# A change to a kernel

A Trainium2 kernel in raw Bass. Each change is traced through the code before it is run; then its result is given, and at the end why.

## The inputs

From the reference program:

~~~python
D_MODEL = 2048
BATCH = 1
SEQ = 512
DEPTH = 1
CHUNK = 64
N_MEM = 256
RMS_EPS = 1e-5
NEG_INF = -1e30
A_HEAD_DIM = 64
A_WIDTH = D_MODEL // 4
A_HEADS = A_WIDTH // A_HEAD_DIM
A_PREV_CHUNKS = 8
A_MAX_REL = 128
B_HEAD_DIM = 64
B_WIDTH = D_MODEL // 2
B_HEADS = B_WIDTH // B_HEAD_DIM
B_LORA_W = 64
B_LORA_A = 64
B_LORA_V = 32
B_LORA_G = 160
B_GN_EPS = 64e-5
C_HEAD_DIM = 64
C_WIDTH = D_MODEL // 4
C_HEADS = C_WIDTH // C_HEAD_DIM
C_KV_HEADS = 2
C_KV_WIDTH = C_KV_HEADS * C_HEAD_DIM
C_WINDOW = 128
C_PREV_CHUNKS = C_WINDOW // CHUNK - 1
T5_BUCKETS = 32
T5_MAX_DIST = 128
MIX_WIDTH = A_WIDTH + B_WIDTH + C_WIDTH
X_HEADS = 4
X_HEAD_DIM = 128
X_WIDTH = X_HEADS * X_HEAD_DIM
D_FF = 4 * D_MODEL
B_SHIFT_SIZES = (B_WIDTH, B_WIDTH, B_WIDTH, B_LORA_W, B_LORA_A, B_LORA_G)
B_SHIFT_WIDTH = sum(B_SHIFT_SIZES)
B_SHIFT_SPLITS = [int(i) for i in np.cumsum(B_SHIFT_SIZES)[:-1]]
B_OFF = 3 * A_WIDTH
C_OFF = B_OFF + B_SHIFT_WIDTH
~~~

The reference program's inputs, by name, type and shape:

~~~text
x: float32 [1, 512, 2048]
mem: float32 [1, 256, 2048]
norm_mix: float32 [1, 2048]
w_in: float32 [1, 2048, 5664]
w_vres_down: float32 [0, 2048, 32]
w_out: float32 [1, 2048, 2048]
a_rel_bias: float32 [1, 257, 8]
rwkv_mu: float32 [1, 3360]
rwkv_mu_vres: float32 [0, 32]
rwkv_w0: float32 [1, 1024]
rwkv_w_up: float32 [1, 64, 1024]
rwkv_a0: float32 [1, 1024]
rwkv_a_up: float32 [1, 64, 1024]
rwkv_v0: float32 [0, 1024]
rwkv_v_up: float32 [0, 32, 1024]
rwkv_g_up: float32 [1, 160, 1024]
rwkv_k_k: float32 [1, 1024]
rwkv_k_a: float32 [1, 1024]
rwkv_r_k: float32 [1, 16, 64]
rwkv_ln_w: float32 [1, 1024]
rwkv_ln_b: float32 [1, 1024]
c_sinks: float32 [1, 8]
t5_bias: float32 [32, 8]
norm_x: float32 [1, 2048]
norm_mem: float32 [1, 2048]
x_wq: float32 [1, 2048, 512]
x_wk: float32 [1, 2048, 512]
x_wv: float32 [1, 2048, 512]
x_wo: float32 [1, 512, 2048]
norm_mlp: float32 [1, 2048]
mlp_w1: float32 [1, 2048, 8192]
mlp_w2: float32 [1, 8192, 2048]
norm_final: float32 [2048]
~~~

## The kernel

This version passes the check below. Parts that the changes do not touch are left out, as marked.

~~~python
from contextlib import ExitStack
import numpy as np
import concourse.bass as bass
from concourse import mybir
F32 = mybir.dt.float32
F32R = mybir.dt.float32r
ALU = mybir.AluOpType
ACT = mybir.ActivationFunctionType
P = 128
SEQ, D, N_MEM, D_FF = 512, 2048, 256, 8192
TT = SEQ // P
KT = D // P
# ... lines 13 to 18 left out
UNITS = 8
RAW = 4
LORA_W, PAIR_W, REST_W = 288, 384, 512
SPL_IN, SPL = 3, 2
SPLIT_W = max(SPL_IN * 2 * PAIR_W, SPL * 2 * REST_W)
# ... lines 24 to 26 left out
G_IN = G_A + A_TILES // 3
G_XK, G_XV = G_IN, G_IN + 1
G_WR, G_WA = G_IN + 2, G_IN + 4
G_XQ, G_XO, G_MLP = G_IN + 6, G_IN + 7, G_IN + 8
# ... lines 31 to 33 left out
FT = D_FF // MLP_CHUNKS // P
FOLD = 7
RMS_EPS, GN_EPS = 1e-5, 64e-5
LOGW = float(np.exp(-0.5))
MASKED = -1e30
# ... lines 39 to 44 stand in the diff
B = 32
def hybrid_layer(nc, x, x_turned, mem_turned, gains, w_lora, w_pairs, w_rest, w_down, pair_prm, fin_prm, gup_tail, lora_mu,
                 a_line, c_line, sinks, norm_final, out):
    top = ExitStack()
    with top:
        def alloc(stack):
            return lambda name, shape, dt=F32: stack.enter_context(nc.sbuf_tensor(name, shape, dt))
# ... lines 52 to 54 left out
        act_hi = sb("act_hi", [P, KT, SEQ], F32R)
        act_lo = sb("act_lo", [P, KT, SEQ], F32R)
        w_raw = sb("w_raw", [P, RAW, 2 * REST_W])
        w_hi = sb("w_hi", [P, SPLIT_W], F32R)
        w_lo = sb("w_lo", [P, SPLIT_W], F32R)
        ident = sb("ident", [P, P])
# ... lines 61 to 64 left out
        rms = sb("rms", [P, 8])
        rq = sb("rq", [P, 8, TT])
        ps = top.enter_context(nc.psum_tensor("ps", [P, 8, 512], F32))
# ... lines 68 to 126 left out
        mid_hi = s3("mid_hi", [P, 8, SEQ], F32R)
        mid_lo = s3("mid_lo", [P, 8, SEQ], F32R)
# ... lines 129 to 133 left out
        xk_t, xv_t = s3("xk_t", [P, 4, N_MEM]), s3("xv_t", [P, 4, N_MEM])
# ... lines 135 to 145 left out
        xq_t = s6("xq_t", [P, 4, SEQ])
        xv_tok = s6("xv_tok", [P, 2, 512])
        x_zero = s6("x_zero", [P, N_MEM])
        x_s, x_p, x_pT = s6("x_s", [P, 2, N_MEM]), s6("x_p", [P, 4, N_MEM]), s6("x_pT", [P, 2, N_MEM])
# ... lines 150 to 174 left out
        HALF = (slice(0, L), slice(L, P))
# ... lines 176 to 184 left out
        def bank(b):
            return ps[:, b, :]
# ... lines 187 to 198 left out
        def in_slot(buf, n):
            first = n % SPL_IN * 2 * PAIR_W
            return buf[:, first:first + width_of("lora" if n < UNITS else "pair")]
        def rest_slot(buf, u):
            return buf[:, u % SPL * 2 * REST_W:(u % SPL + 1) * 2 * REST_W]
# ... lines 204 to 212 left out
        S_XK, S_XV, S_WR, S_WA, S_XQ, S_XO, S_MLP = 0, 1, 2, 6, 10, 11, 15
        RWKV_KT = list(range(4, 12))
        ATT_KT = [0, 1, 2, 3, 12, 13, 14, 15]
        def tiles_of(buf):
            return lambda kt: buf[:, kt, :]
        def cross_in(act, mid):
            def tile(kt):
                if kt < 8:
# ... lines 221 to 227 stand in the diff
        A11, A12, A21, A22, S1, S2, S4 = range(7)
        M1, M2, M6, M5 = (A11, B11, True, 0, 0), (A12, B21, True, 0, 0), (S2, BT, False, 0, 1), (S1, B11, True, 1, 1)
        M7, M3, M4 = (A21, B12, False, 1, 1), (S4, B22, False, 0, 1), (A22, B21, False, 1, 0)
        PRODUCTS = ((M1, M2, M6, M5, M7, M3, M4), (M1, M2, M6, M5, M7, M4, M3))
# ... lines 232 to 239 left out
        def low_of(a):
            return (first_lo, 0) if a == A11 else (sum_lo, a)
        def quarter(buf, slot):
            return buf[:, slot, :, :].rearrange("p k n -> p (k n)")
# ... lines 244 to 250 stand in the diff
        def a_window(i):
            return 0, P * (i + 1)
        def c_window(i):
            return (0, P) if i == 0 else (P * (i - 1), 2 * P)
# ... lines 255 to 266 left out
        def _(sp):
            def unit(n_wait, slot, dst_w, src):
                if n_wait is not None:
                    sp.wait_ge(s["w_split"], n_wait)
# ... lines 271 to 324 left out
            sp.wait_ge(s["w_used"], UNITS * G_MLP)
# ... lines 326 to 339 left out
            sp.wait_ge(s["out_stored"], 16 * TT)
        @block.gpsimd
        def _(pool):
# ... lines 343 to 352 left out
            pool.sem_inc(s["zeroed"], 1)
# ... lines 354 to 470 left out
        def _(act):
            def copy(dst, src, scale=1.0):
                return nc.scalar.activation(dst, src, ACT.Copy, scale=scale)
            def hi(slot, landed, dst, used):
                act.wait_ge(w_landed[slot], 16 * landed)
                if used is not None:
                    act.wait_ge(s["w_used"], used)
                copy(dst, w_raw[:, slot, 0:dst.shape[-1]]).then_inc(s["w_hi_done"], 1)
            def hi_in(n):
                hi(n % RAW, n // RAW + 1, in_slot(w_hi, n), n - SPL_IN + 1 if n >= SPL_IN else None)
            def hi_next(g, u, last=False):
                g, u = (g, u + 1) if u + 1 < UNITS else (g + 1, 0)
                if not last:
                    hi(u % RAW, 2 * g + u // RAW + 1, rest_slot(w_hi, u), UNITS * g + u - SPL + 1)
# ... lines 485 to 487 left out
            def root(k, tiles):
                act.sem_inc(s["ssq_act"], 1)
                act.wait_ge(s["ms_ready"], k - 1)
                nc.scalar.activation(rms[:, 4:4 + tiles], rms[:, 0:tiles], ACT.Sqrt).then_inc(s["rms_sqrt"], 1)
            def load_tables(func):
                nc.scalar.activation(tiny[:, :], ident[:, 0:1], func)
                act.drain()
            def set_squares(sidx, nb):
                junk = relu_t if sidx < S_MLP else b_raw
                for t in range(TT):
                    act.wait_ge(s["bank_evac"], 4 * sidx + t + 1)
                    square_sum(t, nb, h[:, t, nb * 512:(nb + 1) * 512], junk[:, t % 2, 0:SEQ])
            def gained_hi(kt, gidx, dst, src):
                copy(dst[:, kt, :], src[:, kt, :], scale=gain[:, gidx, kt:kt + 1]).then_inc(s["norm_hi"], 1)
# ... lines 502 to 505 left out
            def squared(j, kt, dst, src):
                if kt >= 4:
                    act.wait_ge(s["sum_ready"], KT * j + kt - 3)
                nc.scalar.activation(dst[:, kt % 4, :], src[:, kt, :], ACT.Square).then_inc(s["sq_ready"], 1)
            def row_root(j, row):
                act.wait_ge(s["row_mean"], j + 1)
                nc.scalar.activation(row, row, ACT.Sqrt).then_inc(s["row_root"], 1)
            def turned_hi(k, nb, gidx, tile):
                for kt in range(4 * nb, 4 * nb + 4):
                    act.wait_ge(s["tr_mm"], KT * (k - 2) + kt + 1)
                    copy(tile(kt), bank(turn_bank(k, kt)), scale=gain[:, gidx, kt:kt + 1]).then_inc(s["norm_hi"], 1)
            act.wait_ge(s["zeroed"], 1)
# ... lines 518 to 527 left out
            def position(p, g):
# ... lines 529 to 553 left out
                if p == 3 and elem:
                    act.wait_ge(s["vtok_mm"], q + 1)
                    copy(v_tok[par][:, :], bank(3)).then_inc(s["vtok_ev"], 1)
                if p == 4 and elem:
                    act.wait_ge(s["cum_ready"], q + 1)
                    nc.scalar.activation(g_pad[:, :, 1:1 + L], chunks(cs), ACT.Exp, scale=-LOGW).then_inc(s["g_ready"], 1)
                    nc.scalar.activation(g_inv[:, :], cs[:, :], ACT.Exp, scale=LOGW).then_inc(s["g_ready"], 1)
                if p == 5 and fin:
                    act.wait_ge(s["gate_mm"], f + 1)
                    copy(gs[:, :], bank(5)).then_inc(s["gate_ev"], 1)
                if p == 6 and elem:
                    act.wait_ge(s["ss_max"], q + 1)
                    nc.scalar.activation(pad[1][:, 1:1 + SEQ], pad[1][:, 1:1 + SEQ], ACT.Sqrt).then_inc(s["ss_sqrt"], 1)
                if p == 7 and fin:
                    act.wait_ge(s["var_eps"], f + 1)
                    nc.scalar.activation(ysq[:, :], ysq[:, :], ACT.Sqrt).then_inc(s["var_sqrt"], 1)
                if p == 7 and elem:
                    load_tables(ACT.Exp)
                if p == 9 and elem:
                    act.wait_ge(s["ktok_mm"], q + 1)
                    copy(k_tok[par][:, :], bank(3)).then_inc(s["ktok_ev"], 1)
                if p == 13 and elem:
                    act.wait_ge(s["btok_mm"], q + 1)
                    copy(b_tok[par][:, :], bank(3)).then_inc(s["btok_ev"], 1)
                if p == 22 and elem:
                    act.wait_ge(s["turned"], T_PER_PAIR * (q + 1))
                    for k in range(4):
                        rows, first = block_rows(k), k % 2 * B
# ... lines 582 to 588 left out
            for g in range(G_IN):
                _, (c, chain), (f, fin) = stages(g)
                if fin:
# ... lines 592 to 594 left out
                    copy(yc[:, :], bank(7)).then_inc(s["y_ev"], 1)
                for u in range(UNITS):
# ... lines 597 to 610 left out
                    if chain:
                        act.wait_ge(s["z_mm"], NC * c + u + 1)
                        copy(z_s[:, :], ps[:, 6, 0:L]).then_inc(s["z_ev"], 1)
                    position(3 * u, g)
                    if chain:
                        act.wait_ge(s["u_mm"], NC * c + u + 1)
                        copy(u_s[:, :], ps[:, 6, L:2 * L]).then_inc(s["u_ev"], 1)
# ... lines 618 to 620 left out
            def att_turned(n, half):
# ... lines 622 to 625 left out
                copy(att_pT[:, half, 0:keys], ps[:, 6, 0:keys]).then_inc(s["pT_ev"], 1)
# ... lines 627 to 635 left out
            def att_step(st):
# ... lines 637 to 642 left out
                if n >= 0 and n % 4 == 3:
                    t = n // 4
                    act.wait_ge(s["o_mm"], n + 1)
                    copy(act_hi[:, t if t < 4 else t + 8, :], bank(7)).then_inc(s["o_hi"], 1)
            act.wait_ge(s["sink_in"], 16)
            for g in range(G_XK, G_XQ):
                for u in range(UNITS):
# ... lines 650 to 653 left out
                    if v < TT:
                        act.wait_ge(s["vt_mm"], v + 1)
                        copy(vt[:, v, :], ps[:, 6:8, :].rearrange("p a b -> p (a b)")[:, 0:640]).then_inc(s["vt_ev"], 1)
                    if 4 <= v < 4 + PAIRS:
                        act.wait_ge(s["y_landed"], 16 * PAIRS)
                        copy(act_hi[:, v, :], y_in[:, v - 4, :]).then_inc(s["y_hi"], 1)
                    for st in att_steps(v) if g < G_WA else ():
                        att_step(st)
                    if g >= G_WA and u % 4 == 0 and v > UNITS * (G_WA - G_XK):
                        nb = (v - UNITS * (G_WA - G_XK)) // 4 - 1
# ... lines 664 to 683 stand in the diff
                    if n >= 4:
                        act.wait_ge(s["xpT_mm"], n - 3)
                    nc.scalar.activation(x_p[:, n % 4, :], x_s[:, n % 2, :], ACT.Exp, bias=x_c[:, n % 4, 1:2],
                                         scale=rq[:, 0, n % 4:n % 4 + 1],
                                         accum_out=x_c[:, n % 4, 2:3]).then_inc(s["xp_exp"], 1)
                n = st - 2
                if 0 <= n < 16:
# ... lines 691 to 703 stand in the diff
                    turned_hi(3, u // 2 - 1, 3, tiles_of(act_hi))
            def up_hi(c, u):
                g = G_MLP + c
                hi(u % RAW, 2 * g + u // RAW + 1, rest_slot(w_hi, u), UNITS * g + u - SPL + 1)
            def op_hi(c, n):
# ... lines 709 to 715 left out
                copy(b_hi[:, n % 2, :], b_raw[:, b, :]).then_inc(s["op_hi"], 1)
            def mid_squares(c, last=False):
# ... lines 718 to 725 left out
                if last:
                    act.wait_ge(s["raw_done"], 4 * c + 2)
                    copy(quarter(sum_hi, A21), quarter(sums, A21)).then_inc(s["mh_done"], 1)
# ... lines 729 to 733 left out
            def sum_his(c):
                for i, a in ((2, S2), (1, S1), (3, A21), (4, S4)):
                    act.wait_ge(s["s_ready"], 4 * c + i)
                    copy(quarter(sum_hi, a), quarter(sums, a)).then_inc(s["mh_done"], 1)
# ... lines 738 to 763 left out
            for u in range(UNITS):
                if u + 2 < UNITS - 1:
                    up_hi(MLP_CHUNKS, u + 2)
                if u == UNITS - 4:
                    act.wait_ge(w_landed[3], 16 * (2 * G_LAST + 2))
                    act.wait_ge(s["op_used"], op_used_at(MLP_CHUNKS - 2, 13))
                    copy(b_hi[:, 0, :], w_raw[:, 3, :]).then_inc(s["w_hi_done"], 1)
# ... lines 771 to 774 left out
            for t in range(TT):
                act.wait_ge(s["bank_evac"], 4 * (S_MLP + 3) + t + 1)
# ... lines 777 to 779 left out
                nc.scalar.activation(rms[:, 4 + t:5 + t], rms[:, t:t + 1], ACT.Sqrt).then_inc(s["rms_sqrt"], 1)
                act.wait_ge(s["last_root"], t + 1)
                copy(h[:, t, 0:3 * 512], h[:, t, 0:3 * 512], scale=rms[:, t:t + 1]).then_inc(s["out_scaled"], 1)
        @block.vector
        def _(dve):
            V = nc.vector
            def lo(n, slot, dst, high):
                dve.wait_ge(s["w_hi_done"], n + 1)
                V.tensor_tensor(dst, w_raw[:, slot, 0:dst.shape[-1]], high.bitcast(F32),
                                ALU.subtract).then_inc(s["w_split"], 1)
            def lo_in(n):
                lo(n, n % RAW, in_slot(w_lo, n), in_slot(w_hi, n))
            def lo_next(g, u, last=False):
                g, u = (g, u + 1) if u + 1 < UNITS else (g + 1, 0)
                if not last:
                    lo(UNITS * g + u, u % RAW, rest_slot(w_lo, u), rest_slot(w_hi, u))
# ... lines 796 to 799 left out
            def inverse_rms(k, tiles, parts):
                dve.wait_ge(s["ssq_act"], k - 1)
                V.tensor_reduce(rms[:, 0:tiles], ssq[:, 0:tiles, 0:parts], axis=mybir.AxisListType.X, op=ALU.add)
                dve.drain()
                V.tensor_scalar(rms[:, 0:tiles], rms[:, 0:tiles], 1.0 / D, RMS_EPS, ALU.mult, ALU.add).then_inc(s["ms_ready"], 1)
                dve.wait_ge(s["rms_sqrt"], k - 1)
                V.reciprocal(rms[:, 0:tiles], rms[:, 4:4 + tiles])
                dve.drain()
            def summed(j, kt, total, sq):
                dve.wait_ge(s["sq_ready"], KT * j + kt + 1)
                if kt == 0:
                    V.tensor_copy(total, sq[:, 0, :]).then_inc(s["sum_ready"], 1)
                else:
                    dve.wait_ge(s["sum_ready"], KT * j + kt)
# ... lines 814 to 820 left out
            def gained_lo(k, kt, gidx, dst_hi, dst_lo, src):
                dve.wait_ge(s["norm_hi"], KT * k + kt + 1)
                V.scalar_tensor_tensor(dst_lo[:, kt, :], src[:, kt, :], gain[:, gidx, kt:kt + 1],
                                       dst_hi[:, kt, :].bitcast(F32), ALU.mult, ALU.subtract).then_inc(s["norm_lo"], 1)
# ... lines 825 to 828 left out
            def turned_lo(k, nb, gidx, tile_hi, tile_lo):
                for kt in range(4 * nb, 4 * nb + 4):
                    dve.wait_ge(s["norm_hi"], KT * k + kt + 1)
                    V.scalar_tensor_tensor(tile_lo(kt), bank(turn_bank(k, kt)), gain[:, gidx, kt:kt + 1],
                                           tile_hi(kt).bitcast(F32), ALU.mult, ALU.subtract).then_inc(s["norm_lo"], 1)
            dve.wait_ge(s["gain_in"], 16)
            dve.wait_ge(s["zeroed"], 1)
# ... lines 836 to 854 left out
            def position(p, g):
# ... lines 856 to 885 left out
                if p == 5 and elem:
                    dve.wait_ge(s["ss_mm"], q + 1)
                    V.tensor_scalar(T2, bank(4), 1e-24, None, ALU.max).then_inc(s["ss_max"], 1)
                if p == 5 and fin:
                    dve.wait_ge(s["var_mm"], f + 1)
                    V.tensor_scalar(ysq[:, :], bank(3), GN_EPS, None, ALU.add).then_inc(s["var_eps"], 1)
# ... lines 892 to 918 left out
                if p == 10 and elem:
# ... lines 920 to 922 left out
                    V.tensor_tensor(bonv[q % 3][:, :], bank(5), vv[:, :], ALU.mult).then_inc(s["bon_ev"], 1)
# ... lines 924 to 958 left out
            def evacuate(g, m):
                if m < 2:
                    dve.wait_ge(s["in_done"], 2 * g + m + 1)
                else:
                    dve.wait_ge(s["w_used"], UNITS * (g + 1))
# ... lines 964 to 1067 left out
            def add_set(units, par, nb, seams=None):
                if seams is None:
                    dve.wait_ge(s["w_used"], units)
                for t in range(TT):
                    if seams is not None and t < 3:
                        dve.wait_ge(s["seam"], seams + t + 1)
                    elif seams is not None:
                        dve.wait_ge(s["w_used"], units)
                    dst = h[:, t, nb * 512:(nb + 1) * 512]
                    V.tensor_tensor(dst, dst, bank(4 * par + t), ALU.add).then_inc(s["bank_evac"], 1)
            def scaled_by_row(units, dst):
                dve.wait_ge(s["w_used"], units)
# ... lines 1080 to 1089 stand in the diff
                    v = UNITS * (g - G_XK) + u
                    todo = att_steps(v) if g < G_WA else []
                    for st in todo:
# ... lines 1093 to 1098 stand in the diff
                        lo_next(g, u)
                    if v == 2:
                        row_mean(1, mem_row, 5, N_MEM)
                        inverse_row(1, mem_row)
                    if 4 <= v < 4 + PAIRS:
                        dve.wait_ge(s["y_hi"], v - 3)
                        V.tensor_tensor(act_lo[:, v, :], y_in[:, v - 4, :], act_hi[:, v, :].bitcast(F32),
                                        ALU.subtract).then_inc(s["y_lo"], 1)
                    if g < G_WR and u == UNITS - 1:
# ... lines 1108 to 1130 stand in the diff
                    if n >= 2:
                        dve.wait_ge(s["xp_exp"], n - 1)
                    V.tensor_tensor_reduce(out=x_s[:, n % 2, :], in0=ps[:, n % 2, 0:N_MEM], in1=x_zero[:, :],
                                           scale=1.0, scalar=-3e38, op0=ALU.add, op1=ALU.max,
                                           accum_out=x_c[:, n % 4, 0:1]).then_inc(s["xs_max"], 1)
                    dve.wait_ge(s["xs_max"], n + 1)
                    V.tensor_scalar(x_c[:, n % 4, 1:2], x_c[:, n % 4, 0:1], rq[:, 0, n % 4:n % 4 + 1], -1.0,
                                    ALU.mult, ALU.mult).then_inc(s["xs_neg"], 1)
                n = st - 1
                if 0 <= n < 16:
                    dve.wait_ge(s["xp_exp"], n + 1)
                    V.reciprocal(x_c[:, n % 4, 0:1], x_c[:, n % 4, 2:3])
                    dve.drain()
                    V.tensor_scalar(x_p[:, n % 4, :], x_p[:, n % 4, :], x_c[:, n % 4, 0:1], None,
                                    ALU.mult).then_inc(s["xp_ready"], 1)
# ... lines 1146 to 1155 stand in the diff
                    add_set(UNITS * G_XO + u + 1, (S_XO + u // 2) % 2, u // 2)
            def up_lo(c, u):
                lo(UNITS * (G_MLP + c) + u, u % RAW, rest_slot(w_lo, u), rest_slot(w_hi, u))
            def op_lo(c, n):
                dve.wait_ge(s["op_hi"], 14 * c + n + 1)
# ... lines 1161 to 1189 left out
            def op_add(c, n):
# ... lines 1191 to 1194 left out
                for t in range(2):
                    dst = h[:, 2 * i + t, cols]
                    V.tensor_tensor(dst, dst, bank(2 * SET_OF[n] + t), ALU.add).then_inc(s["op_evac"], 1)
            def rectified(c, m):
                if m < 3:
                    dve.wait_ge(s["f_done"], 3 * c + m + 1)
                else:
                    dve.wait_ge(s["w_used"], UNITS * (G_MLP + c + 1))
# ... lines 1203 to 1250 left out
            for u in range(UNITS):
# ... lines 1252 to 1254 left out
                if u == 2:
# ... lines 1256 to 1258 left out
                    last.then_inc(s["rq_ready"], 1)
                if u == 5:
                    dve.wait_ge(s["row_mm"], 3)
                    V.tensor_copy(inv_row, bank(0)).then_inc(s["op_evac"], 2)
# ... lines 1263 to 1270 left out
            for u in range(UNITS):
# ... lines 1272 to 1275 left out
                nb = u // 2
                if u % 2 == 0 and u:
                    dve.wait_ge(s["gout_in"], 16)
                    dve.wait_ge(s["squares_done"], nb)
# ... lines 1280 to 1284 left out
            def finish(t):
# ... lines 1286 to 1289 left out
                V.tensor_scalar(rms[:, one], rms[:, one], 1.0 / D, RMS_EPS, ALU.mult, ALU.add).then_inc(s["ms_ready"], 1)
                dve.wait_ge(s["rms_sqrt"], t + 3)
                V.reciprocal(rms[:, one], rms[:, 4 + t:5 + t]).then_inc(s["last_root"], 1)
# ... lines 1293 to 1295 left out
            for t in range(TT):
                dve.wait_ge(s["last_done"], t + 1)
                dst = h[:, t, 3 * 512:]
                V.tensor_tensor(dst, dst, bank(4 * ((S_MLP + 3) % 2) + t), ALU.add).then_inc(s["bank_evac"], 1)
                if t:
                    finish(t - 1)
            finish(TT - 1)
        @block.tensor
        def _(pe):
            mm = nc.tensor.matmul
            def split_mm(dst, a_hi, a_lo, b_hi, b_lo, start, stop, again=False):
                mm(dst, a_hi, b_hi, start=start, stop=False, skip_group_check=again)
                mm(dst, a_hi, b_lo, start=False, stop=False, skip_group_check=again)
                return mm(dst, a_lo, b_hi, start=False, stop=stop, skip_group_check=again)
            def row_of_sums(j, total, b, n):
                pe.wait_ge(s["ones_set"], 1)
                pe.wait_ge(s["sum_ready"], KT * (j + 1))
# ... lines 1313 to 1318 stand in the diff
                last.then_inc(s["tr_mm"], 1)
            def both(dst, lhsT, rhs, start, stop):
                for hf in HALF:
                    last = mm(dst[hf], lhsT[hf], rhs[hf], start=start, stop=stop)
# ... lines 1323 to 1331 left out
            def diagonal_grams(b, lhsT, rhs):
                for c in range(NC):
                    for k in (0, 2, 1, 3):
                        hf, cols = HALF[k // 2], block_cols(c, k)
# ... lines 1336 to 1365 left out
            def position(p, g):
# ... lines 1367 to 1370 left out
                if p == 0 and elem:
# ... lines 1372 to 1376 left out
                    mm(bank(4), prm[0:L, N_PRM:], lora[0:L, 0, :], start=True, stop=True).then_inc(s["zw_mm"], 1)
                    mm(bank(5), prm[L:P, N_PRM:], lora[L:P, 0, :], start=True, stop=True).then_inc(s["za_mm"], 1)
# ... lines 1379 to 1383 left out
                if p == 4 and elem:
                    pe.wait_ge(s["sq_k"], q + 1)
                    pe.wait_ge(s["zw_ev"], q + 1)
                    mm(bank(4), ones2[:, :], T1, start=True, stop=True).then_inc(s["ss_mm"], 1)
                if p == 5 and fin:
# ... lines 1389 to 1394 left out
                    mm(bank(3), mean2[:, :], ysq[:, :], start=True, stop=True).then_inc(s["var_mm"], 1)
                    pe.wait_ge(s["fprm_in"], 32 * (f + 1))
                    mm(bank(5), fprm[:, 2:2 + P], lora[:, 1, :], start=True, stop=False)
                    mm(bank(5), gup2[96:P, :], lora[96:P, 2, :], start=False, stop=True).then_inc(s["gate_mm"], 1)
                if p == 8 and elem:
# ... lines 1400 to 1403 left out
                    mm(bank(5), ones2[:, :], T1, start=True, stop=True).then_inc(s["bon_mm"], 1)
# ... lines 1405 to 1480 left out
            for g in range(G_IN):
                _, (c, chain), _ = stages(g)
                cols = (0, P, 160) if g == 0 else (0, P, 2 * P)
                for u in range(UNITS):
                    pe.wait_ge(s["w_split"], UNITS * g + u + 1)
                    wh = in_slot(w_hi, UNITS * g + u).rearrange("p (c n) -> p c n", c=2)
                    wl = in_slot(w_lo, UNITS * g + u).rearrange("p (c n) -> p c n", c=2)
# ... lines 1488 to 1490 left out
                    if g == 0:
                        pe.wait_ge(s["norm_lo"], 2 * u + 2 if u else 1)
                    for third in range(3):
# ... lines 1494 to 1500 left out
                        for k, m in combos[2 * third:2 * third + 2]:
                            kt = 2 * u + k
                            if g == 0 and kt == 1:
                                pe.wait_ge(s["norm_lo"], 2)
# ... lines 1505 to 1511 left out
                    last.then_inc(s["w_used"], 1)
            v_src = [att_pT[:, 0, :]] + [pad[i][:, 1:1 + SEQ] for i in range(3)] + [att_pT[:, 1, :]]
            def v_tiles(kb):
                if kb:
                    pe.wait_ge(s["vt_ev"], kb)
# ... lines 1517 to 1520 left out
            def att_scores(n):
                kind, t, i, key0, keys = unit_of(n)
                if n == 0:
                    pe.wait_ge(s["vt_ev"], TT)
# ... lines 1525 to 1541 left out
            def att_out(n):
# ... lines 1543 to 1546 left out
                nb = keys // P
# ... lines 1548 to 1560 left out
            def rest_unit(n, u, stationary, a_hi, a_lo, kts, cols, par, first, last_kt, reused, side=None, turned_out=None,
                          by_bank=False):
                pe.wait_ge(s["w_split"], n + 1)
                wh = rest_slot(w_hi, u).rearrange("p (c n) -> p c n", c=2)
                wl = rest_slot(w_lo, u).rearrange("p (c n) -> p c n", c=2)
                combos = [(k, m) for m in range(4) for k in range(2)] if by_bank else [(k, m) for k in range(2) for m in range(4)]
                for i, (k, m) in enumerate(combos):
                    kt = kts[k]
                    if side is not None:
                        side(i)
                    mp = slice(m * P, (m + 1) * P)
                    if kt == first and reused is not None:
                        pe.wait_ge(s["bank_evac"], 4 * reused + m + 1)
                    if kt == first and turned_out is not None:
                        pe.wait_ge(s["norm_lo"], turned_out + m + 1)
                    start, stop = kt == first, kt == last_kt
                    if stationary == "w":
                        last = split_mm(ps[:, 4 * par + m, 0:cols], wh[:, k, mp], wl[:, k, mp],
                                        a_hi(kt), a_lo(kt), start, stop)
                    else:
                        last = split_mm(bank(4 * par + m), a_hi(kt)[:, mp], a_lo(kt)[:, mp], wh[:, k, :], wl[:, k, :],
                                        start, stop)
                    if by_bank and stop and m < 3:
                        last.then_inc(s["seam"], 1)
                last.then_inc(s["w_used"], 1)
            pe.wait_ge(s["norm_lo"], 2 * KT)
# ... lines 1587 to 1589 left out
            for g in range(G_XK, G_XQ):
                for u in range(UNITS):
                    v = UNITS * (g - G_XK) + u
                    todo = att_steps(v) if g < G_WA else []
                    turned_nb = (v - UNITS * (G_WA - G_XK)) // 4 - 1 if g >= G_WA and u % 4 == 1 else -1
                    def side(i):
                        if v == 0 and i < 3:
                            pe.wait_ge(s["in_evac"], 3 * (G_IN - 1) + i + 1)
                        if v == 2 and i == 0:
                            row_of_sums(1, mem_sum, 5, N_MEM)
                        if v < TT and i == 4:
                            v_tiles(v)
                        if turned_nb >= 0 and i % 2 == 0:
                            turn_h(2, 4 * turned_nb + i // 2)
                        if len(todo) == 1 and i % 2 == 1:
                            att_part(todo[0], i // 2)
                        elif len(todo) == 2:
                            att_part(todo[i // 4], i % 4)
                    n = UNITS * g + u
                    if g < G_WR:
                        rest_unit(n, u, "w", tiles_of(mem_hi), tiles_of(mem_lo), (2 * u, 2 * u + 1), N_MEM, 0, 0, KT - 1,
                                  S_XK if g == G_XV else None, side)
                        continue
                    kts = RWKV_KT if g < G_WA else ATT_KT
                    nb = (v - 2 * UNITS) // 4 % 4
                    sidx = (S_WR if g < G_WA else S_WA) + nb
                    if g == G_WR and u == 0:
                        pe.wait_ge(s["y_lo"], PAIRS)
                    if g == G_WA and u < 4:
                        pe.wait_ge(s["o_lo"], 2 * u + 2)
                    reused = sidx - 1 if sidx <= S_WA else None if sidx == S_WA + 1 else sidx - 2
                    k0 = 2 * (u % 4)
                    rest_unit(n, u, "a", tiles_of(act_hi), tiles_of(act_lo), kts[k0:k0 + 2], 512,
# ... lines 1623 to 1646 stand in the diff
                       start=True, stop=True).then_inc(s["xs_mm"], 1)
# ... lines 1648 to 1677 stand in the diff
                if opening:
                    pe.wait_ge(s["norm_lo"], 3 * KT + 2 * u + 2)
                wh = rest_slot(w_hi, u).rearrange("p (c n) -> p c n", c=2)
                wl = rest_slot(w_lo, u).rearrange("p (c n) -> p c n", c=2)
                combos = [(k, m) for k in range(2) for m in range(FT)]
                if u == UNITS - 1 or u == 0 and not opening:
                    combos = [(k, m) for m in range(FT) for k in range(2)]
                for i, (k, m) in enumerate(combos):
                    kt, mp = 2 * u + k, slice(m * P, (m + 1) * P)
                    if opening and u == 1 and i < 4:
                        turn_h(3, 12 + i)
                    if opening and u == 4 and i == 0:
                        pe.wait_ge(s["ones_set"], 2)
                        pe.wait_ge(s["rq_ready"], 2)
                        pe.wait_ge(s["norm_lo"], 4 * KT)
                        mm(bank(0), one_t[:, :], inv_row, start=True, stop=True).then_inc(s["row_mm"], 1)
                    if kt == 0 and opening:
                        pe.wait_ge(s["bank_evac"], 4 * (S_MLP - 2) + m + 1)
                        pe.wait_ge(s["norm_lo"], 3 * KT + 8 + m + 1)
# ... lines 1697 to 1702 left out
                last.then_inc(s["w_used"], 1)
# ... lines 1704 to 1726 left out
            def whole_product(u, t, k):
# ... lines 1728 to 1730 left out
                wh, wl = (b_hi[:, 0, :], b_lo[:, 0, :]) if u == UNITS - 1 else (rest_slot(w_hi, u), rest_slot(w_lo, u))
                wh, wl = wh.rearrange("p (c n) -> p c n", c=2), wl.rearrange("p (c n) -> p c n", c=2)
# ... lines 1733 to 1742 left out
            for u in range(UNITS - 2):
                pe.wait_ge(s["w_split"], n + u + 1)
                pe.wait_ge(s["ml_done"], 7 * (MLP_CHUNKS - 1) + 2 * (u % 2) + 2)
                for k in range(2):
                    for t in range(TT):
# ... lines 1748 to 1751 left out
                        if u == 4 and k == 0:
                            pe.wait_ge(s["bank_evac"], 4 * S_MLP + t + 1)
                        last = whole_product(u, t, k)
                last.then_inc(s["w_used"], 1)
            pe.wait_ge(s["w_split"], n + UNITS)
            for t in range(TT):
                pe.wait_ge(s["bank_evac"], 4 * (S_MLP + 1) + t + 1)
# ... lines 1759 to 1762 left out
def kernel(x, mem, norm_mix, w_in, w_vres_down, w_out, a_rel_bias, rwkv_mu, rwkv_mu_vres, rwkv_w0, rwkv_w_up, rwkv_a0,
           rwkv_a_up, rwkv_v0, rwkv_v_up, rwkv_g_up, rwkv_k_k, rwkv_k_a, rwkv_r_k, rwkv_ln_w, rwkv_ln_b, c_sinks,
           t5_bias, norm_x, norm_mem, x_wq, x_wk, x_wv, x_wo, norm_mlp, mlp_w1, mlp_w2, norm_final):
    import math
    import concourse.bacc as _bacc
    from concourse.bass_utils import run_bass_kernel_spmd as _run
    def units(w):
        rows, cols = w.shape
# ... lines 1771 to 1776 stand in the diff
    c_off = b_off + 3 * b_w + LORA_W
    pair_of = [np.concatenate([wi[:, b_off + j * b_w + p * P:b_off + j * b_w + (p + 1) * P] for j in range(3)], axis=1)
               for p in range(PAIRS)]
    q_cols = np.concatenate([np.arange(hd * L, (hd + 1) * L) for t in range(4) for hd in (t, 4 + t)])
    w_c = np.concatenate([wi[:, c_off + q_cols], wi[:, c_off + 512:c_off + 768]], axis=1)
    w_lora = units(wi[:, b_off + 3 * b_w:c_off])
    w_pairs = np.concatenate(by_columns(w_c, PAIR_W) + [units(w) for w in pair_of] + by_columns(wi[:, 0:b_off], PAIR_W))
    wo_p = np.concatenate([wo[0:1536], wo[1536 + q_cols]])
    w1, w2 = arr(mlp_w1)[0], arr(mlp_w2)[0]
    mlp, down = [], []
    for c in range(MLP_CHUNKS):
        f = slice(c * FT * P, (c + 1) * FT * P)
        mlp += by_columns(w1[:, f], REST_W)
        if c == MLP_CHUNKS - 1:
            mlp += by_columns(w2[f], REST_W)
            continue
        for half in range(2):
            for i in range(2):
                for j in range(2):
# ... lines 1796 to 1802 stand in the diff
    mu = arr(rwkv_mu)[0]
    vecs = [mu[0:1024], mu[1024:2048], mu[2048:3072], arr(rwkv_w0)[0], arr(rwkv_a0)[0], arr(rwkv_k_k)[0],
            arr(rwkv_k_a)[0], arr(rwkv_r_k)[0].reshape(-1)]
    prm = np.stack([v.reshape(PAIRS, P) for v in vecs], axis=2)
    wa_up = np.concatenate([arr(rwkv_w_up)[0], arr(rwkv_a_up)[0]], axis=0).reshape(P, PAIRS, P).transpose(1, 0, 2)
    g_up = arr(rwkv_g_up)[0].reshape(160, PAIRS, P).transpose(1, 0, 2)
    fin = np.stack([arr(rwkv_ln_w)[0].reshape(PAIRS, P), arr(rwkv_ln_b)[0].reshape(PAIRS, P)], axis=2)
    mul = mu[3072:]
    rel_a = np.clip(np.arange(A_KEYS + P - 1) - (P - 1), -128, 128) + 128
    dist = (P - 1) - np.arange(C_KEYS + P - 1)
    near = np.abs(dist)
# ... lines 1814 to 1832 left out
~~~

## The check

Each version is built for the chip and then run in the instruction-level simulator with its race detector on. The run must end, and the outputs must be finite and agree with the reference within bounds. A version can fail by a data race, a semaphore race, a deadlock, NaN or inf, wrong values, a read of memory that it has not written, or a refusal by the build. The simulator fills memory that was never written with NaN and refuses most reads of bytes that still belong to an earlier tile.

## Change 1, to the kernel above

~~~diff
--- before.py
+++ after.py
@@ -39,6 +39,7 @@
 A_KEYS, C_KEYS = 512, 256
 ATT_PAIRS = 32
 X_SCALE = 128.0 ** -0.5
+XQ_UNITS = ((0, 0), (1, 0), (0, 1), (1, 1), (2, 0), (2, 1), (3, 0), (3, 1))
 MU_R, MU_K, MU_V, W0, A0, K_K, K_A, R_K, N_PRM = range(9)
 HALF_W0, HALF_A0, ONE_MINUS_KA = range(3)
 LEVELS = [2, 4, 8, 16]
@@ -221,7 +222,13 @@
                     return act[:, 4 + kt, :]
                 return mid[:, kt - 4, :] if kt < 12 else act[:, kt, :]
             return tile
+        def x_steps(v):
+            if v == UNITS:
+                return list(range(12, 19))
+            return list(range(4 * (v - 4), 4 * (v - 3))) if v in (4, 5) else [2 * v - 4, 2 * v - 3] if v in (6, 7) else []
         def turn_bank(k, kt):
+            if k == 2 and kt >= 12:
+                return kt % 4
             sidx = S_WA if k == 2 else S_XO
             return 4 * ((sidx + kt // 4) % 2) + kt % 4
         B11, B12, B21, B22, BT = range(5)
@@ -244,7 +251,8 @@
         def att_steps(v):
             if v < 4:
                 return []
-            steps_ = [v - 4] if v < 23 else [2 * v - 27, 2 * v - 26] if v < 28 else [v + 1]
+            first = v - 4 + min(max(v - 19, 0) // 2, 5)
+            steps_ = [first, first + 1] if v in (20, 22, 24, 26, 28) else [first]
             return [st for st in steps_ if st <= ATT_PAIRS]
         def mem_tiles(p, g):
             return range(2 * (p - 9), 2 * (p - 8)) if g == G_IN - 1 and 9 <= p < 17 else ()
@@ -664,20 +672,7 @@
                         set_squares(S_WA + nb, nb)
                     if g >= G_WA and u % 4 == 1 and v > UNITS * (G_WA - G_XK) + 1:
                         turned_hi(2, (v - UNITS * (G_WA - G_XK)) // 4 - 1, 1, cross_in(act_hi, mid_hi))
-            for u in range(UNITS):
-                hi_next(G_XQ, u)
-                if u == 0:
-                    load_tables(ACT.Sqrt)
-                    set_squares(S_WA + 3, 3)
-                if u == 1:
-                    turned_hi(2, 3, 1, cross_in(act_hi, mid_hi))
-                if u == 2:
-                    root(2, TT)
-                    load_tables(ACT.Exp)
-            for kb in range(2):
-                act.wait_ge(s["xvt_mm"], kb + 1)
-                copy(xv_tok[:, kb, :], bank(6)).then_inc(s["xvt_ev"], 1)
-            for st in range(16 + 3):
+            def x_step(st):
                 n = st
                 if n < 16:
                     act.wait_ge(s["xs_neg"], n + 1)
@@ -691,13 +686,30 @@
                     act.wait_ge(s["xpT_mm"], n + 1)
                     if n >= 2:
                         act.wait_ge(s["xo_mm"], n - 1)
-                    copy(x_pT[:, n % 2, :], ps[:, 2 + n % 2, 0:N_MEM]).then_inc(s["xpT_ev"], 1)
+                    copy(x_pT[:, n % 2, :], ps[:, 2, n % 2 * N_MEM:(n % 2 + 1) * N_MEM]).then_inc(s["xpT_ev"], 1)
                 n = st - 3
                 if n >= 0 and n % 4 == 3:
                     act.wait_ge(s["xo_mm"], n + 1)
-                    copy(mid_hi[:, n // 4, :], bank(4 + (n // 4) % 2)).then_inc(s["xo_hi"], 1)
+                    copy(mid_hi[:, n // 4, :], bank(3)).then_inc(s["xo_hi"], 1)
+            for u in range(UNITS):
+                hi_next(G_XQ, u)
+                if u == 0:
+                    turned_hi(2, 3, 1, cross_in(act_hi, mid_hi))
+                    load_tables(ACT.Sqrt)
+                    set_squares(S_WA + 3, 3)
+                if u == 2:
+                    root(2, TT)
+                    load_tables(ACT.Exp)
+                if u == 3:
+                    for kb in range(2):
+                        act.wait_ge(s["xvt_mm"], kb + 1)
+                        copy(xv_tok[:, kb, :], bank(2)).then_inc(s["xvt_ev"], 1)
+                for st in x_steps(u):
+                    x_step(st)
             for u in range(UNITS):
                 hi_next(G_XO, u)
+                for st in x_steps(UNITS + u):
+                    x_step(st)
                 if u % 2 == 0 and u:
                     set_squares(S_XO + u // 2 - 1, u // 2 - 1)
                 if u % 2 == 1 and u > 1:
@@ -1080,10 +1092,9 @@
                 dve.wait_ge(s["row_ready"], 2)
                 for m in range(4):
                     V.tensor_tensor(dst[:, m, :], ps[:, m, 0:N_MEM], mem_row, ALU.mult).then_inc(s["bank_evac"], 1)
-            def copy_set(units, sidx, dst, n):
+            def copy_query(m, units):
                 dve.wait_ge(s["w_used"], units)
-                for m in range(4):
-                    V.tensor_copy(dst[:, m, :], ps[:, 4 * (sidx % 2) + m, 0:n]).then_inc(s["bank_evac"], 1)
+                V.tensor_copy(xq_t[:, m, :], bank(4 + m)).then_inc(s["bank_evac"], 1)
             dve.wait_ge(s["sink_in"], 16)
             for g in range(G_XK, G_XQ):
                 for u in range(UNITS):
@@ -1093,6 +1104,9 @@
                         att_step(st)
                         if st == todo[0]:
                             lo_next(g, u)
+                    if g == G_WR + 1 and u % 4 == 3 or g == G_WR and u == 7:
+                        nb = (v - UNITS * 2) // 4 % 4
+                        add_set(UNITS * g + u + 1, 0, nb, 3 * nb)
                     for st in todo:
                         att_out_lo(st)
                     if not todo:
@@ -1108,23 +1122,15 @@
                         scaled_by_row(UNITS * (g + 1), (xk_t, xv_t)[g - G_XK])
                     if g == G_WR and u == 3:
                         dve.wait_ge(s["h_in"], 16 * TT)
-                    if g >= G_WR and u % 4 == 3:
+                    if g == G_WR and u == 3:
+                        add_set(UNITS * g + u + 1, 0, 0, 0)
+                    if g >= G_WA and u % 4 == 3:
                         nb = (v - UNITS * 2) // 4 % 4
-                        add_set(UNITS * g + u + 1, nb % 2 if g >= G_WA else 0, nb, 3 * nb if g < G_WA else None)
+                        add_set(UNITS * g + u + 1, nb % 2, nb)
                     if g >= G_WA and u % 4 == 1 and v > UNITS * (G_WA - G_XK) + 1:
                         turned_lo(2, (v - UNITS * (G_WA - G_XK)) // 4 - 1, 1, cross_in(act_hi, mid_hi),
                                   cross_in(act_lo, mid_lo))
-            for u in range(UNITS):
-                lo_next(G_XQ, u)
-                if u == 1:
-                    turned_lo(2, 3, 1, cross_in(act_hi, mid_hi), cross_in(act_lo, mid_lo))
-                if u == 2:
-                    inverse_rms(2, TT, 4)
-                    V.tensor_scalar(rq[:, 0, :], rms[:, 0:TT], X_SCALE, None, ALU.mult).then_inc(s["rq_ready"], 1)
-            copy_set(UNITS * (G_XQ + 1), S_XQ, xq_t, SEQ)
-            dve.wait_ge(s["zeroed"], 2)
-            dve.wait_ge(s["rq_ready"], 1)
-            for st in range(16 + 3):
+            def x_step(st):
                 n = st
                 if n < 16:
                     dve.wait_ge(s["xs_mm"], n + 1)
@@ -1146,10 +1152,27 @@
                 n = st - 3
                 if n >= 0 and n % 4 == 3:
                     dve.wait_ge(s["xo_hi"], n // 4 + 1)
-                    V.tensor_tensor(mid_lo[:, n // 4, :], bank(4 + (n // 4) % 2), mid_hi[:, n // 4, :].bitcast(F32),
+                    V.tensor_tensor(mid_lo[:, n // 4, :], bank(3), mid_hi[:, n // 4, :].bitcast(F32),
                                     ALU.subtract).then_inc(s["xo_lo"], 1)
             for u in range(UNITS):
+                if u in (3, 4, 6):
+                    copy_query({3: 0, 4: 1, 6: 2}[u], UNITS * G_XQ + u)
+                lo_next(G_XQ, u)
+                if u == 0:
+                    turned_lo(2, 3, 1, cross_in(act_hi, mid_hi), cross_in(act_lo, mid_lo))
+                if u == 2:
+                    inverse_rms(2, TT, 4)
+                    V.tensor_scalar(rq[:, 0, :], rms[:, 0:TT], X_SCALE, None, ALU.mult).then_inc(s["rq_ready"], 1)
+                    dve.wait_ge(s["zeroed"], 2)
+                    dve.wait_ge(s["rq_ready"], 1)
+                for st in x_steps(u):
+                    x_step(st)
+            for u in range(UNITS):
+                if u == 0:
+                    copy_query(3, UNITS * (G_XQ + 1))
                 lo_next(G_XO, u)
+                for st in x_steps(UNITS + u):
+                    x_step(st)
                 if u % 2 and u > 1:
                     turned_lo(3, u // 2 - 1, 3, tiles_of(act_hi), tiles_of(act_lo))
                 if u % 2:
@@ -1313,6 +1336,8 @@
                 mm(ps[:, b, 0:n], ones[:, :], total, start=True, stop=True).then_inc(s["row_mm"], 1)
             def turn_h(k, kt):
                 pe.wait_ge(s["bank_evac"], 4 * ((S_WA if k == 2 else S_XO) + kt // 4 + 1))
+                if k == 2 and kt >= 12:
+                    pe.wait_ge(s["norm_lo"], k * KT + kt - 3)
                 for t in range(TT):
                     last = nc.tensor.transpose(ps[:, turn_bank(k, kt), t * P:(t + 1) * P], h[:, t, kt * P:(kt + 1) * P],
                                                ident[:, :])
@@ -1623,24 +1648,17 @@
                               nb % 2 if g >= G_WA else 0, kts[0], kts[-1], reused, side,
                               2 * KT + 4 * (nb - 2) if g >= G_WA and nb >= 2 else None,
                               g < G_WA and u % 4 in (0, 3))
-            for u in range(UNITS):
-                def side(i):
-                    if u == 1 and i % 2 == 0:
-                        turn_h(2, 12 + i // 2)
-                pe.wait_ge(s["norm_lo"], 2 * KT + 2 * u + 2)
-                rest_unit(UNITS * G_XQ + u, u, "w", cross_in(act_hi, mid_hi), cross_in(act_lo, mid_lo), (2 * u, 2 * u + 1),
-                          SEQ, S_XQ % 2, 0, KT - 1, S_XQ - 2, side, 2 * KT + 8)
-            for kb in range(2):
+            def x_values(kb):
                 if kb:
                     pe.wait_ge(s["xvt_ev"], kb)
                 for t in range(4):
-                    last = nc.tensor.transpose(ps[:, 6, t * P:(t + 1) * P], xv_t[:, t, kb * P:(kb + 1) * P], ident[:, :])
+                    last = nc.tensor.transpose(ps[:, 2, t * P:(t + 1) * P], xv_t[:, t, kb * P:(kb + 1) * P], ident[:, :])
                 last.then_inc(s["xvt_mm"], 1)
-            pe.wait_ge(s["xvt_ev"], 2)
-            pe.wait_ge(s["bank_evac"], 4 * S_XO)
-            for st in range(16 + 3):
+            def x_step(st):
                 n = st
                 if n < 16:
+                    if n % 4 == 0:
+                        pe.wait_ge(s["bank_evac"], 4 * S_XQ + n // 4 + 1)
                     if n >= 2:
                         pe.wait_ge(s["xs_max"], n - 1)
                     mm(ps[:, n % 2, 0:N_MEM], xq_t[:, n // 4, (n % 4) * P:(n % 4 + 1) * P], xk_t[:, n // 4, :],
@@ -1648,30 +1666,57 @@
                 n = st - 2
                 if 0 <= n < 16:
                     pe.wait_ge(s["xp_ready"], n + 1)
-                    if n >= 2:
-                        pe.wait_ge(s["xpT_ev"], n - 1)
+                    pe.wait_ge(s["xpT_ev"], n - 1) if n >= 2 else pe.wait_ge(s["xvt_ev"], 2)
                     for b in range(2):
-                        last = nc.tensor.transpose(ps[:, 2 + n % 2, b * P:(b + 1) * P], x_p[:, n % 4, b * P:(b + 1) * P],
-                                                   ident[:, :])
+                        last = nc.tensor.transpose(ps[:, 2, n % 2 * N_MEM + b * P:n % 2 * N_MEM + (b + 1) * P],
+                                                   x_p[:, n % 4, b * P:(b + 1) * P], ident[:, :])
                     last.then_inc(s["xpT_mm"], 1)
                 n = st - 3
                 if n >= 0:
                     t, i = n // 4, n % 4
                     pe.wait_ge(s["xpT_ev"], n + 1)
-                    if i == 0 and t >= 2:
-                        pe.wait_ge(s["xo_lo"], t - 1)
+                    if i == 0 and t:
+                        pe.wait_ge(s["xo_lo"], t)
                     for b in range(2):
-                        last = mm(ps[:, 4 + t % 2, i * P:(i + 1) * P], xv_tok[:, b, t * P:(t + 1) * P],
+                        last = mm(ps[:, 3, i * P:(i + 1) * P], xv_tok[:, b, t * P:(t + 1) * P],
                                   x_pT[:, n % 2, b * P:(b + 1) * P], start=b == 0, stop=b == 1)
                     last.then_inc(s["xo_mm"], 1)
-            pe.wait_ge(s["xo_lo"], 4)
+            for u, (m, half) in enumerate(XQ_UNITS):
+                n = UNITS * G_XQ + u
+                pe.wait_ge(s["w_split"], n + 1)
+                pe.wait_ge(s["norm_lo"], 3 * KT if half else 2 * KT + 8)
+                wh = rest_slot(w_hi, u).rearrange("p (c n) -> p c n", c=8)
+                wl = rest_slot(w_lo, u).rearrange("p (c n) -> p c n", c=8)
+                todo = x_steps(u)
+                for k in range(8):
+                    kt = 8 * half + k
+                    if u == 0 and k >= 4:
+                        turn_h(2, 8 + k)
+                    if u == 3 and k % 4 == 0:
+                        x_values(k // 4)
+                    if len(todo) == 4 and k % 2 == 0:
+                        x_step(todo[k // 2])
+                    if len(todo) == 2 and k in (2, 6):
+                        x_step(todo[k // 4])
+                    if kt == 0:
+                        pe.wait_ge(s["bank_evac"], 4 * (S_WA + 3) + m + 1)
+                    last = split_mm(bank(4 + m), wh[:, k, :], wl[:, k, :], cross_in(act_hi, mid_hi)(kt),
+                                    cross_in(act_lo, mid_lo)(kt), kt == 0, kt == KT - 1)
+                last.then_inc(s["w_used"], 1)
             for u in range(UNITS):
                 nb, k0 = u // 2, 2 * (u % 2)
+                todo = x_steps(UNITS + u)
                 def side(i):
+                    if u == 0 and i == 0:
+                        pe.wait_ge(s["xo_lo"], 2)
+                    if u == 1 and i % 4 == 0:
+                        pe.wait_ge(s["xo_lo"], 3 + i // 4)
+                    if todo and i:
+                        x_step(todo[i - 1])
                     if u % 2 == 1 and u > 1 and i < 4:
                         turn_h(3, 4 * (nb - 1) + i)
                 rest_unit(UNITS * G_XO + u, u, "a", tiles_of(mid_hi), tiles_of(mid_lo), (k0, k0 + 1), 512, (S_XO + nb) % 2,
-                          0, 3, S_XO + nb - 2, side, 3 * KT + 4 * (nb - 2) if nb >= 2 else None)
+                          0, 3, S_XQ if nb < 2 else S_XO + nb - 2, side, 3 * KT + 4 * (nb - 2) if nb >= 2 else None)
             def up_unit(c, u, opening=False):
                 n = UNITS * (G_MLP + c) + u
                 pe.wait_ge(s["w_split"], n + 1)
@@ -1771,6 +1816,9 @@
         return w.reshape(rows // (2 * P), 2, P, cols).transpose(0, 2, 1, 3).reshape(rows // (2 * P), P, 2 * cols)
     def by_columns(w, n):
         return [units(w[:, j:j + n]) for j in range(0, w.shape[1], n)]
+    def by_heads(w):
+        return np.stack([w[hf * 8 * P:(hf + 1) * 8 * P, m * P:(m + 1) * P].reshape(8, P, P).transpose(1, 0, 2).reshape(P, 8 * P)
+                         for m, hf in XQ_UNITS])
     arr = np.asarray
     wi, wo = arr(w_in)[0], arr(w_out)[0]
     b_off, b_w = 1536, 1024
@@ -1796,7 +1844,7 @@
                     rows, cols = c * FT * P + i * 2 * P, j * 2 * REST_W + half * REST_W
                     down.append(units(w2[rows:rows + 2 * P, cols:cols + REST_W]))
     w_rest = np.concatenate([units(arr(x_wk)[0]), units(arr(x_wv)[0])] + by_columns(wo_p[512:1536], REST_W)
-                            + by_columns(np.concatenate([wo_p[0:512], wo_p[1536:]]), REST_W) + [units(arr(x_wq)[0])]
+                            + by_columns(np.concatenate([wo_p[0:512], wo_p[1536:]]), REST_W) + [by_heads(arr(x_wq)[0])]
                             + by_columns(arr(x_wo)[0], REST_W) + mlp)
     def feature(v):
         return arr(v).reshape(-1, P).T
~~~

### Trace

1. Hunks in order.
- `XQ_UNITS`: (head m, half) per unit of G_XQ.
- `x_steps(v)`, `turn_bank`: step lists; banks 0-3 for k == 2, kt >= 12.
- `att_steps`: new attention schedule.
- ACT: `x_step`; reads of banks 2 and 3; sems `xvt_mm`, `xpT_mm`, `xpT_ev`, `xo_hi`.
- DVE: `copy_query` (banks 4+m, `xq_t`, `bank_evac`); `add_set` moved; `x_step` with bank 3.
- PE `turn_h`: new `norm_lo` wait.
- PE: `x_values` into bank 2, `x_step` into banks 0/1, 2, 3; new XQ loop into banks 4+m; XO `side` and `reused`.
- Host: `by_heads` layout of `x_wq`.

2. Step lists. `x_steps`: v=4 gives 0-3, v=5 gives 4-7, v=6 gives 8,9, v=7 gives 10,11, v=8 gives 12-18. All of 0..18 appear once. On PE, XO u=0 runs `todo[i-1]` for i=1..7, seven steps.
`att_steps`: v=19 gives 15; v=20 gives 16,17; v=21 gives 18; v=22 gives 19,20; v=26 gives 25,26; v=28 gives 28,29; v=29,30,31 give 30,31,32. The old end was also 32 at v=31. The sequence has no gap.

3. Host layout. A `by_heads` unit is [128, 8·128] = 1024 columns = `2 * REST_W`. PE views it with c=8, so `wh[:, k, :]` holds rows (8·half+k)·128 onward and the columns of head m. This is the lhsT for kt = 8·half+k, and the output in bank 4+m is q transposed for head m. Each head has its own bank, with start at kt 0 and stop at kt 15. Shapes agree.

4. `copy_query` counts. Head 0 ends at u=2 (`w_used` = 8·G_XQ+3), and DVE at u=3 waits for `UNITS * G_XQ + u`, the same value. Head 1 ends at u=3 (+4, copied at u=4), head 2 at u=5 (+6, copied at u=6), head 3 at u=7 (+8). `bank_evac` is 40 after WA set 9, and the copies make it 41..44. PE waits `4 * S_XQ + n // 4 + 1` = 41..44, which matches.

5. `turn_h(2, 12..15)` into banks 0-3. It waits `bank_evac` >= 4·(6+3+1) = 40. It also waits `norm_lo` >= 32+kt-3, which for kt=12 is 41, the low part of kt=8. The old `turn_bank(2, 8)` is 4·((6+2)%2)+0 = bank 0, so bank 0 is free. The XQ kt==0 wait is 37+m, set 9 leaving bank 4+m. Half-1 units wait `norm_lo` 48, so banks 0-3 are read out before u=2 and before `x_values` at u=3. Closed.

6. Deadlock in XQ u=0? PE waits `w_split` for unit 0, produced by the last WA trip. ACT does `hi_next` (unit 1, needing `w_used` 8·G_XQ), then `turned_hi`, which waits on `tr_mm` from PE's k=4..7. DVE does `lo_next`, then `turned_lo`. PE's `bank_evac` 40 comes from DVE's last WA `add_set`, issued earlier. Nothing is circular.
At u=4 DVE does `copy_query(1)`, `lo_next` of unit 5 and steps 0-3; PE's steps at k=0,2,4,6 are served in turn. At XO u=0, i=0, `xo_lo` 2 comes from st=10 in u=7. No cycle shows.

7. Bank 2 now holds both halves of the transposed probabilities. Before the change n used bank `2 + n % 2`, two banks. Now both are `ps[:, 2, n % 2 * N_MEM ...]`. The PE writer of n waits `xp_ready` n+1 and `xpT_ev` n-1, so only the copy of n-2 is known to be complete. The ACT reader of n waits `xpT_mm` n+1 and `xo_mm` n-1.
Question: can PE's transpose of n+1 into columns 256-511 overlap ACT's copy of n from columns 0-255?

8. Order by hand, n=0 and n=1.
- PE st=2: transposes n=0, `xpT_mm`=1.
- PE st=3: score n=3, then transpose n=1, which waits `xp_ready` 2 and, since n<2, only `xvt_ev` 2. The wait `xpT_ev` >= 1 of the out step stands after this transpose.
- ACT st=2: exp n=2, then the copy of n=0 from bank 2, incrementing `xpT_ev` to 1.
- `xp_ready` 2 comes from DVE st=2 (n=1), after `xp_exp` 2, which is ACT's st=1 exp. That precedes ACT's copy of n=0 and says nothing about it.
- The score n=3 waits `xs_max` 2 from DVE st=1, also unrelated to the copy.
So no semaphore chain leads from the copy of n=0 to the transpose of n=1. In reverse, the copy waits only `xpT_mm` 1. The two accesses are unordered, on all 128 partitions of bank 2, in disjoint columns.

9. Middle and last trips. Transpose n=7 (st=9) waits `xpT_ev` 6; the preceding out step at st=8 (n=5) waited `xpT_ev` 6 too. The copy of n=6 raises it to 7 and is not awaited. `xp_ready` 8 rests on exp 7 from ACT st=7, while copy 6 is in ACT st=8. The same gap holds for n=15 against copy 14. The Trainium skill, PSUM — Partial Sum Buffer, states that two engines on one bank and quadrant collide even at disjoint columns, a TensorE write against a ScalarE read included, and that guards must go by bank. This is a bank conflict on every step from st=3.

10. Banks 0, 1 and 3. Score n waits `xs_max` n-1, the read of the same bank by n-2, as before. Bank 3: the out step with i==0 waits `xo_lo` t, after ACT's and DVE's reads of head t-1. ACT reads after `xo_mm` 4t+4, DVE after `xo_hi`. Each i-slice is its own closed group of two matmuls. Ordered.

11. XO phase. `(S_XO + 0) % 2` = 1, so nb=0 uses banks 4-7, with `reused` = S_XQ giving waits 41+m on the query copies. u=0 reads `mid` tiles 0,1 after `xo_lo` 2; u=1 reads tile 2 after 3 and tile 3 after 4. nb=1 takes banks 0-3 at u=2, after `xo_lo` 4 has closed the steps. `mid_hi[:, 0]` is written during XQ, while `cross_in` reads `mid[:, kt - 4]` for kt 8..11, tiles 4..7. These are disjoint.

12. Moved `add_set`. For g=G_WR u=7 and G_WR+1 u=3,7 it now precedes `att_out_lo`. Those units are v=23, 27, 31, each with one attention step. It waits on `seam` and `w_used` of the same unit. The body of `att_part`, which could wait on `att_out_lo`, is left out, so this is not decided here. The `h_in` wait still precedes the first `add_set` at u=3. The lifetimes of the `s6` buffers against the earlier use are also left out.

13. Weighing. Counts, layout and banks 0, 1, 3 and 4-7 close. Bank 2 does not: PE's transpose of n+1 and ACT's copy of n share the bank with no ordering on any schedule, first at XQ u=4, st=3. No earlier fault follows from the printed lines. The forecast is a PSUM bank conflict reported by the race detector.

Verdict before the run: it fails with a data race (chance of passing: 12 in 100).

### Result

The version failed with a data race.

~~~text
PsumBankConflict: PSUM bank conflict (core 0): PE WRITE(ps) and the earlier Activation READ(ps) both use PSUM bank 2, partitions 0-31, and nothing orders them: the earlier instruction is Activation instruction #752 and engine PE is only synchronized with Activation instructions through #750.
Prior Instruction I-3652 : ACT Activation wait:S[xpT_mm]>=1 out=[dt.float32@x_pT_set:[[512, 128], [1, 256]]] in=[dt.float32@ps_set+1024:[[4096, 128], [1, 256]], 0, 1, 0] func=ActivationFunctionType.Copy  update:S[xpT_ev]++1
Current Instruction I-19962 :  PE Matmult wait:S[xvt_ev]>=2 out=[dt.float32@ps_set+1280:[[4096, 128], [1, 128]]] in=[dt.float32@ident_set:[[128, 128], [1, 128]], dt.float32@x_p_set+256:[[1024, 128], [1, 128]]] start_tensor_calc=True stop_tensor_calc=True is_transpose=True tile_size=(128, 128) tile_position=(0, 0) 
~~~

## Trying a fix

Steps 8 and 9 found it: `ps_set+1024` is ACT's copy of n=0, `ps_set+1280` PE's first transpose of n=1, guarded only by `xvt_ev` 2. Sharing bank 2 across parities set it off; each transpose n needs copy n-1, so `xpT_ev` at least n.

~~~diff
--- before.py
+++ after.py
@@ -1667,5 +1667,5 @@
                 if 0 <= n < 16:
                     pe.wait_ge(s["xp_ready"], n + 1)
-                    pe.wait_ge(s["xpT_ev"], n - 1) if n >= 2 else pe.wait_ge(s["xvt_ev"], 2)
+                    pe.wait_ge(s["xpT_ev"], n) if n else pe.wait_ge(s["xvt_ev"], 2)
                     for b in range(2):
                         last = nc.tensor.transpose(ps[:, 2, n % 2 * N_MEM + b * P:n % 2 * N_MEM + (b + 1) * P],
~~~

Transpose n now follows the copy of n-1, and copy n still follows transpose n through `xpT_mm`, so bank 2 alternates. No cycle arises: copy n-1 stands in ACT's st=n+1 and needs only PE's transpose n-1 and output n-3, both before PE's st=n+2. Banks 0, 1 and 3 close by their own waits. The remaining risk is a fault later in XQ or XO, perhaps an `s6` buffer whose placement is left out. Chance of passing: 85 in 100.

The patched version passed the check.

The run confirms that ordering transpose n after copy n-1 ends the fault; it was not run on a chip. The patch cures it and gives up the overlap of transpose n with copy n-1. Two phrases of the try are too strong. "guarded only by `xvt_ev` 2": the transpose also waits `xp_ready` 2. "needs only": copy n-1 also stands behind ACT's exp of n+1, which waits `xs_neg` n+2 and thus, for n up to 14, PE's score n+1, also before st=n+2.

## Why change 1 failed

The deciding rule comes from the Trainium skill, PSUM — Partial Sum Buffer: two engines must not use one bank and quadrant at once, even at disjoint columns. Before the change, `ps[:, 2 + n % 2, ...]` gave n and n-1 separate banks, so a wait for the copy of n-2 sufficed.

On a chip (not run), overlap would by that page raise `PSUM_COLLISION` and mostly give the ACT read wrong data.

The trace in hindsight. Steps 7 and 8 decided it and hold, and so does step 9 up to its last sentence. "every step from st=3" reaches too far: the last transpose, n=15, is in st=17, and st=18 has none, so the unordered pairs are in st=3 to st=17. The failing run stopped before the later trips of step 9; the patch covers them with the same line. Step 12 rested on left-out lines (`att_part`, the `s6` lifetimes) and left them open. The patched version differs from the failing one only in the `xpT_ev` wait, so in the simulator the moved `add_set` does not deadlock and the earlier use of those buffers raises nothing. The trace named no second fault, and the run showed none.

To carry over. When two alternating PSUM buffers are folded from two banks into column halves of one bank on the same quadrants, recount the waits: the writer's wait on the reader of n-2 alone no longer suffices, and the matmul or transpose of n must also be ordered against the other engine's read of n-1 (in the patch, after it), by a wait or by a chain of others.
